# A change to a kernel

A Trainium2 kernel in raw Bass. Each change is traced through the code before it is run; then its result is given, and at the end why.

## The inputs

From the reference program:

~~~python
D_MODEL = 1024
BATCH = 1
SEQ = 1024
DEPTH = 1
DEC_BATCH = 1
DEC_SEQ = 32
PAST_LEN = 256
CHUNK = 64
A_HEADS = 8
A_DK = 128
A_DV = 128
A_WIDTH = A_HEADS * A_DK
POOL_WINDOWS = (2, 4, 8, 16)
POOL_GROUPS = 4
POOL_GDIM = 128
B_WIDTH = POOL_GROUPS * POOL_GDIM
POOL_BUF = max(POOL_WINDOWS) - 1
D_FF = 2816
PLE_DIM = 256
IN_WIDTH = 4 * A_WIDTH + B_WIDTH + 2 * D_MODEL
IN_SPLITS = (A_WIDTH, 2 * A_WIDTH, 3 * A_WIDTH, 4 * A_WIDTH,
             4 * A_WIDTH + B_WIDTH, 4 * A_WIDTH + B_WIDTH + D_MODEL)
N_NORMS = 8
EPS = 1e-6
kernel_name = 'hgrn2_pool_macaron_streaming_step'
_drawn_inputs = setup_inputs
def setup_inputs(seed: int = 0) -> dict:
    key = jax.random.key(seed)
    ks = jax.random.split(key, 24)
    def nrm(k, shape, scale):
        return jax.random.normal(k, shape, jnp.float32) * scale
    return {
        'x_prompt': nrm(ks[0], (BATCH, SEQ, D_MODEL), 1.0),
        'x_sample': nrm(ks[1], (DEC_BATCH, DEC_SEQ, D_MODEL), 1.0),
        'p_prompt': nrm(ks[2], (DEPTH, BATCH, SEQ, PLE_DIM), 1.0),
        'p_sample': nrm(ks[3], (DEPTH, DEC_BATCH, DEC_SEQ, PLE_DIM), 1.0),
        'state_hgrn': nrm(ks[4], (DEPTH, DEC_BATCH, A_HEADS, A_DK, A_DV), 0.5),
        'state_pool': nrm(ks[5], (DEPTH, DEC_BATCH, POOL_BUF, B_WIDTH), 1.0),
        'norm_gains': 1.0 + nrm(ks[6], (DEPTH, N_NORMS, D_MODEL), 0.02),
        'lb_logits': nrm(ks[7], (DEPTH + 1, A_WIDTH), 0.1),
        'w_ffn1_gu': nrm(ks[8], (DEPTH, D_MODEL, 2 * D_FF), D_MODEL ** -0.5),
        'w_ffn1_down': nrm(ks[9], (DEPTH, D_FF, D_MODEL), D_FF ** -0.5),
        'w_in': nrm(ks[10], (DEPTH, D_MODEL, IN_WIDTH), D_MODEL ** -0.5),
        'a_gnorm': 1.0 + nrm(ks[11], (DEPTH, A_DV), 0.02),
        'w_a_up': nrm(ks[12], (DEPTH, A_WIDTH, D_MODEL), A_WIDTH ** -0.5),
        'w_pool': nrm(ks[13], (DEPTH, POOL_GROUPS, POOL_GDIM, POOL_GDIM), POOL_GDIM ** -0.5),
        'pool_scale': 1.0 + nrm(ks[14], (DEPTH, B_WIDTH), 0.1),
        'w_b_up': nrm(ks[15], (DEPTH, B_WIDTH, D_MODEL), B_WIDTH ** -0.5),
        'w_out': nrm(ks[16], (DEPTH, D_MODEL, D_MODEL), D_MODEL ** -0.5),
        'w_ffn2_gu': nrm(ks[17], (DEPTH, D_MODEL, 2 * D_FF), D_MODEL ** -0.5),
        'w_ffn2_down': nrm(ks[18], (DEPTH, D_FF, D_MODEL), D_FF ** -0.5),
        'w_ple_proj': nrm(ks[19], (DEPTH, PLE_DIM, D_MODEL), PLE_DIM ** -0.5),
        'w_ple_gate': nrm(ks[20], (DEPTH, D_MODEL, D_MODEL), D_MODEL ** -0.5),
    }
def setup_inputs(seed=0):
    import zlib
    import numpy as np
    out = dict(_drawn_inputs(seed))
    spreads = {}
    factors = {}
    for name, (base, spread) in spreads.items():
        noise = np.random.default_rng([zlib.crc32(name.encode()), seed]).standard_normal(out[name].shape)
        drawn = base * np.exp(spread * noise) if base else spread * noise
        out[name] = __import__('jax').numpy.asarray(drawn.astype(out[name].dtype))
    for name, factor in factors.items():
        out[name] = (out[name] * factor).astype(out[name].dtype)
    return out
~~~

## The kernel

This version passes the check below. Parts that the changes do not touch are left out, as marked.

~~~python
from contextlib import ExitStack
import concourse.bass as bass
from concourse import mybir
ALU = mybir.AluOpType
ACT = mybir.ActivationFunctionType
F32 = mybir.dt.float32
F16 = mybir.dt.float16
BF16 = mybir.dt.bfloat16
U8 = mybir.dt.uint8
AX_X = mybir.AxisListType.X
P = 128
D_MODEL, SEQ, DEC_SEQ, D_FF = 1024, 1024, 32, 2816
# ... lines 13 to 17 left out
KF = D_FF // P
# ... lines 19 to 23 left out
C = 64
NC = (T + C - 1) // C
TP = NC * C
PT = SEQ // C
# ... lines 28 to 65 left out
HG_PIECES = (["vT"] * 3 + ["kT"] * 3 + ["L32"] * 2 + ["L16"] * 2 + ["D16"] * 2
             + ["P"] * 5 + ["OT"] * 3 + ["O"] * 4)
HG_LAST = (["vT"] * 3 + ["OT"] * 3 + ["kT"] * 3 + ["L32"] * 2 + ["L16"] * 2 + ["D16"] * 2
           + ["P"] * 5 + ["O"] * 4)
POOL_ORDER = (3, 2, 0, 1)
HEAD_UNITS = ((4, 5, 2, 3), (2, 3, -4, -3), (6, 7, 4, 5), (-4, -3, -2, -1))
TOK_TILES = [(0, 4), (4, 7), (7, 9)]
# ... lines 73 to 95 left out
def y_tiles(q):
    tiles, m0 = [], 0
    for name in Y_STAGES[q]:
# ... lines 99 to 104 left out
        for i, kind in enumerate(s["kinds"]):
            tiles += [(name, i, pos, m0 + t // step, g)
                      for pos, (t, g) in enumerate(jobs_of(name, kind)) if t % step == step - 1]
# ... lines 108 to 126 left out
GATE_BUFS = 4
# ... lines 128 to 130 left out
def y_adds(q, m, g):
    tiles = [(m2, g2) for _, _, _, m2, g2 in y_tiles(q)]
    before = tiles[:tiles.index((m, g)) + 1]
    return q * (KD - 1) * G + sum(m2 > 0 for m2, _ in before)
# ... lines 135 to 139 left out
class Plan:
    def __init__(self):
        uses = [0] * 8
# ... lines 143 to 190 left out
    def unit(self, name, i, u, kind=None):
# ... lines 192 to 223 left out
    def piece(self, head, kind, r):
        if isinstance(head, int) and head == HEADS:
            return 5 + r, HEADS * (len(HG_PIECES) // 4) + (self.hg_base[5 + r] - 1)
        order = HG_LAST if isinstance(head, int) and head == HEADS - 1 else HG_PIECES
        n = order.index(kind) + r
        b = 4 + n % 4
        left_out = b > 4 and not (isinstance(head, int) and head == 0 and kind != "O")
        return b, head * (len(HG_PIECES) // 4) + (self.hg_base[b] + n // 4 - left_out)
# ... lines 232 to 236 left out
        kind = s["kinds"][i] if isinstance(i, int) else "M"
# ... lines 238 to 241 left out
        b, uses = self.job(name, i, jobs_of(name, kind).index((t, G - 1)))
# ... lines 243 to 273 left out
    def inc(self, ins, k=1):
# ... lines 275 to 288 left out
def build(nc, xT, pT, weights, cols, lbT, consts, masks, inv_count, state_in, pool_in,
          out_x, out_states, out_pools):
    plan = Plan()
    with ExitStack() as ctx:
        def sb(name, shape, dt):
            return ctx.enter_context(nc.sbuf_tensor(name, shape, dt))
        def sem(name):
            return ctx.enter_context(nc.semaphore(name))
        ops = sb("ops", [P, 2, PRODUCTS, KH, 2 * N], F16)
        hid = sb("hid", [P, KF, G, 2 * N], F16)
# ... lines 299 to 311 left out
        bank = [ctx.enter_context(nc.psum_tensor(f"bank{b}", [P, 512], F32)) for b in range(8)]
# ... lines 313 to 317 left out
        spill = nc.dram_tensor("spill", (4, P, 2, FOLDS, 2 * N), F16, kind="Internal").ap()
# ... lines 319 to 359 left out
        def square_buf(q, n):
            return bank[LAST_BANKS + n % 2][:, 0:N] if q in (0, 2) else pair_buf[:, n % 2, :]
# ... lines 362 to 364 left out
        def rinv(c):
            return bank[norm_bank(c)][:, 0:N]
# ... lines 367 to 425 left out
        vtok = area[:, 10 * TP:10 * TP + 9 * P]
        ktok = area[:, 10 * TP + 9 * P:10 * TP + 18 * P]
# ... lines 428 to 433 left out
        osq = ktok
        R0 = area[:, 10 * TP + 18 * P + TP:10 * TP + 18 * P + TP + 512]
        def orow(head, j):
            if j == 8:
                return work[0:C, 18 * P + 4 * N:19 * P + 4 * N]
# ... lines 439 to 447 left out
        mask_raw = u1[:, 0:3 * C]
# ... lines 449 to 468 left out
        bank_full = [sem(f"bank_full{b}") for b in range(8)]
        bank_read = [sem(f"bank_read{b}") for b in range(8)]
# ... lines 471 to 474 left out
        x_loaded = [[sem(f"x_loaded{g}_{n}") for n in range(SQUARE_PARTS)] for g in range(G)]
# ... lines 476 to 539 left out
        def load_x(eng, g):
            for n, (ks, x) in enumerate(xhalves(0, g)):
# ... lines 542 to 552 left out
        def freed_sem(b):
            return {None: unit_used, "sums": wsum_ready, "ready": unit_ready, "scaled": scaled}[b] if b not in range(8) else bank_full[b]
        @block.sync
        def _(sp):
# ... lines 557 to 593 left out
            def load_folds(name, f, j, k):
                b, uses = plan.product(name, DOWN_PAIRS * j - 1, k, 1) if j else plan.product(
                    UPS[f][1], STAGES[UPS[f][1]]["pairs"] - 1, k, 1)
                sp.wait_ge(bank_full[b], uses + 1)
# ... lines 598 to 601 left out
            for name in ORDER:
# ... lines 603 to 669 left out
                for q in (0, 2):
                    if name == Y_STAGES[q][1]:
                        pairs = Y_STAGES[q][0]
                        for k in (2, 3, 4):
                            b, uses = plan.product(pairs, STAGES[pairs]["pairs"] - 1, k, 1)
                            sp.wait_ge(bank_full[b], uses + 1)
# ... lines 676 to 680 left out
            for g in range(G):
                for n, ks in enumerate(parts_of(UPDATE_PARTS[3])):
# ... lines 683 to 686 left out
        def _(pool):
# ... lines 688 to 732 left out
            def pads():
                last = "ffn1_last"
                b, uses = plan.job(last, 0, G * len(STAGES[last]["ks"]) - 1)
                pool.wait_ge(bank_full[b], uses + 1)
# ... lines 737 to 741 left out
                nc.gpsimd.memset(smask.rearrange("p (c t) -> p c t", t=C)[:, :, 0], 0.0).then_inc(pads_set, 1)
# ... lines 743 to 773 left out
        def _(pe):
# ... lines 775 to 777 left out
            def turn(name, i, kind, rhs, ready=None, hooks=None, order=None, ts=None):
# ... lines 779 to 781 left out
                for pos, (t, g) in enumerate(jobs_of(name, kind)):
# ... lines 783 to 786 left out
                    for k in range(s["ks"][t]):
# ... lines 788 to 796 left out
                        out = bank[b][:, 0:N]
# ... lines 798 to 801 left out
                        if end:
                            mm.then_inc(bank_full[b], 1)
# ... lines 804 to 811 left out
            def pair(name, p, ready=None, hooks=None, rhs=None):
                kh = kh_of(name, p) if isinstance(p, int) else KH
                rhs = rhs or (lambda k, e, kk, w: ops[:, e, k, kk, w * N:(w + 1) * N])
                for k in range(PRODUCTS):
                    slot = plan.slot(name, OP_SLOT + k)
                    for e in range(2):
# ... lines 818 to 823 left out
                        out = bank[b][:, 0:N]
# ... lines 825 to 833 left out
                        mm.then_inc(bank_full[b], 1)
# ... lines 835 to 893 left out
            def piece(head, kind, r, fill):
                b, uses = plan.piece(head, kind, r)
                take(b, uses)
                fill(b).then_inc(bank_full[b], 1)
            def head_transposes(head, kind, src):
                for r, (j0, j1) in enumerate(TOK_TILES):
                    def fill(b, j0=j0, j1=j1):
                        for j in range(j0, j1):
                            w = min(P, TP - j * P)
                            last = nc.tensor.transpose(bank[b][0:w, (j - j0) * P:(j - j0 + 1) * P],
                                                       src[:, j * P:j * P + w], ident)
                        return last
                    piece(head, kind, r, fill)
            def score_part(kind, kk, qq, c):
                keys, queries = kk[:, c * C:(c + 1) * C], qq[:, c * C:(c + 1) * C]
                if kind == "L32":
                    return keys[:, 0:32], queries[:, 32:C]
# ... lines 911 to 913 left out
            def head_scores(head, kind, kk, qq):
                wide = C if kind == "D16" else 32
                for r, (c0, c1) in enumerate([(0, PT), (PT, NC)]):
                    def fill(b, c0=c0, c1=c1):
                        for c in range(c0, c1):
                            h0, at = C * (c % 2), (c - c0) // 2 * wide
                            keys, queries = score_part(kind, kk, qq, c)
                            out = bank[b][h0:h0 + keys.shape[1], at:at + wide]
# ... lines 922 to 925 left out
                    piece(head, kind, r, fill)
            def head_updates(head, rs):
                banks = [plan.piece(head, "P", r) for r in rs]
                for b, uses in banks:
                    take(b, uses)
                for n in range(len(P_CHUNKS[rs[0]])):
                    for r, (b, _) in zip(rs, banks):
                        c = P_CHUNKS[r][n]
                        h0, j = C * (c % 2), c // 2
                        mm = nc.tensor.matmul(bank[b][:, n * P:(n + 1) * P],
                                              ktok[h0:h0 + C, j * P:(j + 1) * P],
                                              vtok[h0:h0 + C, j * P:(j + 1) * P], start=True, stop=True)
                        if n == len(P_CHUNKS[r]) - 1:
                            mm.then_inc(bank_full[b], 1)
            def head_outputs(head):
                pe.wait_ge(chain_ready, head + 1)
                for r, (j0, j1) in enumerate(O_PAIRS):
                    def fill(b, j0=j0, j1=j1):
                        for j in range(j0, j1):
                            w = min(P, TP - j * P)
                            nc.tensor.matmul(bank[b][0:w, (j - j0) * P:(j - j0 + 1) * P], att[0:w, j * P:j * P + w],
                                             vtok[0:w, j * P:(j + 1) * P],
                                             start=(j == j0), stop=True, skip_group_check=True)
                        for c in range(max(2 * j0, 1), min(2 * j1, NC)):
                            h0, n = C * (c % 2), c // 2 - j0
                            last = nc.tensor.matmul(bank[b][h0:h0 + C, n * P:(n + 1) * P],
                                                    W[5][:, c * C:(c + 1) * C], Sn(c - 1 if c < PT else S_IN),
                                                    start=False, stop=True, skip_group_check=True)
                        return last
                    piece(head, "O", r, fill)
            def output_transposes(turn_head, head):
                for r in range(len(O_PAIRS)):
                    b, uses = plan.piece(head, "O", r)
                    pe.wait_ge(bank_read[b], uses + 1)
                for r, (j0, j1) in enumerate(TOK_TILES):
                    def fill(b, j0=j0, j1=j1):
                        for j in range(j0, j1):
                            w = min(P, TP - j * P)
                            last = nc.tensor.transpose(bank[b][:, (j - j0) * P:(j - j0) * P + w],
                                                       orow(head, j)[0:w, :], ident[0:w, 0:w])
                        return last
                    piece(turn_head, "OT", r, fill)
# ... lines 968 to 978 left out
            def head_hooks(h):
# ... lines 980 to 982 left out
                return [{
                    (1, 1): [lambda: values(h), lambda: head_transposes(hh, "vT", V)] + (norms if last else []),
                    (2, 1): [lambda: operands(hh, 1), lambda: head_transposes(hh, "kT", W[3])],
# ... lines 986 to 1046 left out
        def _(act):
# ... lines 1048 to 1063 left out
            def prep(name, i, *us):
                s = STAGES[name]
                for u in us:
# ... lines 1067 to 1073 left out
                    nc.scalar.activation(tmp, raw(slot), ACT.Copy, scale=WS).then_inc(unit_scaled, 1)
                    act.wait_ge(unit_scaled, n)
                    nc.scalar.activation(high(slot), tmp, ACT.Copy).then_inc(unit_high, 1)
            def squares(p, g):
                for part, ks in enumerate(parts_of(SQUARE_PARTS)):
# ... lines 1079 to 1087 left out
            def h_high(p, g, parts=range(PARTS)):
                n = G * p + g
                for part in parts:
                    k0, k1 = part * PART, (part + 1) * PART
                    act.wait_ge(hfull_ready, PARTS * n + part + 1)
                    nc.scalar.activation(h_part(p, g, k0, k1, 0), hq(p, g)[:, k0:k1, :], ACT.Copy)\
                        .then_inc(hhi_ready, 1)
            def silus(f, ns):
                pairs = [pos for pos, (t, _) in enumerate(jobs_of(UPS[f][0], "G")) if t % 2 == 0]
                for n in ns:
# ... lines 1098 to 1102 left out
                    act.wait_ge(bank_full[b], uses + 1)
                    nc.scalar.activation(pair_buf[:, n % 2, :], bank[b][:, 0:N], ACT.Silu, scale=1.0 / WS)\
                        .then_inc(bank_read[b], 1)
            def scale(name, p):
                per = 2 if "passes" in STAGES[name] else 1
                kh = kh_of(name, p) if isinstance(p, int) else KH
                for n, u in enumerate((0, 2, 1, 3)):
# ... lines 1110 to 1114 left out
                    nc.scalar.activation(raw(slot, kh), raw(src, kh), ACT.Copy, scale=WS).then_inc(scaled, 1)
            SOURCE = {0: (scaled, 1), 1: (scaled, 3), 2: (wsum_ready, 2), 3: (wsum_ready, 3),
                      4: (wsum_ready, 1), 5: (wsum_ready, 4), 6: (scaled, 4)}
            def to_high(name, p, ks, freed):
                for k in ks:
# ... lines 1120 to 1126 left out
                    nc.scalar.activation(high(slot, kh), weight_source(name, k, kh), ACT.Copy).then_inc(whi_ready, 1)
# ... lines 1128 to 1143 left out
            def t_high(p, n, at, es=range(2)):
                for g in {2: (0, 1), 3: (0, 1), 1: (2,)}.get(n, ()) if p == 1 else ():
                    act.wait_ge(x_saved[g], saves(1, g))
                for e in es:
                    act.wait_ge(t_summed, 8 * p + at[e])
                    nc.scalar.activation(t_op(n, e, 0), t_sum_of(p, n, e), ACT.Copy).then_inc(t_hi, 1)
# ... lines 1150 to 1215 left out
            def hidden_highs(f, i, odd):
# ... lines 1217 to 1221 left out
                for e in range(2):
                    act.wait_ge(full_ready, full_count(f, i, e))
                    nc.scalar.activation(hidden(i + 2, e)[:, :, 0:N], full_tile(odd, e).rearrange("p (g n) -> p g n", g=2),
                                         ACT.Copy).then_inc(full_high, 1)
            def even_high_half(f, kk, tiles):
# ... lines 1227 to 1230 left out
                nc.scalar.activation(fold_buf(0, kk)[:, :, 0:N], tiles[0][:, :, 0, :], ACT.Copy).then_inc(even_high, 1)
            def odd_high_half(f, kk, m, tiles):
# ... lines 1233 to 1236 left out
                if isinstance(kk, int) and kk == FOLDS - 1:
                    b, uses = plan.product(UPS[f][1], KF - 3, 1, 1)
                    act.wait_ge(bank_full[b], uses + 1)
                buf = fold_buf(m, kk)
                if m == 1:
                    nc.scalar.activation(buf[:, :, 0:N], tiles[0][:, :, 1, :], ACT.Copy).then_inc(odd_high, 1)
                else:
                    nc.scalar.activation(buf[:, :, :, 0:N], tiles[2], ACT.Copy).then_inc(odd_high, 1)
# ... lines 1245 to 1254 left out
            def odd_store(f, kk, m):
# ... lines 1256 to 1260 left out
                dst = spill[2:4, :, :, kk, :] if isinstance(kk, int) else spill[2:4, :, :, bass.ds(kk, 1), :].rearrange(
                    "j p e a c -> j p e (a c)")
                act.dma_start(dst.rearrange("j p e c -> p e j c"), fold_buf(2, kk)).then_inc(spilled[2], 16)
# ... lines 1264 to 1270 left out
            def evac_y(q, name, i, pos, m, g):
# ... lines 1272 to 1275 left out
                act.wait_ge(bank_full[b], uses + 1)
                ins = square_y(q, m, g, bank[b][:, 0:N], 1.0 / WS)
                if m:
                    ins.then_inc(ysq_ready, 1)
                nc.scalar.activation(y_tile(q, g, m), bank[b][:, 0:N], ACT.Copy, scale=gain(2 * q + 1, m))\
                    .then_inc(bank_read[b], 1)
            def summed_y(q, m, g):
# ... lines 1283 to 1287 left out
                nc.scalar.activation(y, y, ACT.Copy, scale=gain(2 * q + 1, m)).then_inc(y_gained, 1)
# ... lines 1289 to 1323 left out
            def down(q):
# ... lines 1325 to 1343 left out
                def evac(tiles):
                    for tile in tiles:
                        evac_y(q, *tile)
                        for name, i, us in after.get(tile[:3], []):
                            prep(name, i, *us)
                if q == 1:
                    evac(before[:1])
                    for g in range(G):
                        load_back(act, q, g)
                    evac(before[1:])
# ... lines 1354 to 1356 left out
                evac(last[0])
# ... lines 1358 to 1360 left out
                evac(last[1][:AHEAD[q]])
                squares(q + 1, 0)
                evac(last[1][AHEAD[q]:])
                for g in range(1, G):
# ... lines 1365 to 1388 left out
                    evac(after_g[:AHEAD_FULL])
                    squares(q + 1, g)
                    h_high(q + 1, g - 1)
                    evac(after_g[AHEAD_FULL:])
# ... lines 1393 to 1403 left out
            def head0_tile(t, g):
                b, uses = plan.head0_job(t, g)
                act.wait_ge(bank_full[b], uses + 1)
# ... lines 1407 to 1409 left out
            def wait_piece(head, kind, r):
                b, uses = plan.piece(head, kind, r)
                act.wait_ge(bank_full[b], uses + 1)
            def v_copy(g):
                b = head0_tile(0, g)
                nc.scalar.activation(gcols(V, g), bank[b][:, 0:N], ACT.Copy, scale=1.0 / WS).then_inc(bank_read[b], 1)
            def og_sigmoid(g):
                b = head0_tile(1, g)
                nc.scalar.activation(hidv[:, 0, g, :], bank[b][:, 0:N], ACT.Sigmoid, scale=1.0 / WS)\
                    .then_inc(sigmoid_ready, 1)
            def q_sigmoid(g):
                b = head0_tile(2, g)
                nc.scalar.activation(gcols(Q, g), bank[b][:, 0:N], ACT.Sigmoid, scale=1.0 / WS).then_inc(sigmoid_ready, 1)
            def f_sigmoid(g):
                b = head0_tile(3, g)
                nc.scalar.activation(gcols(K_, g), bank[b][:, 0:N], ACT.Sigmoid, scale=-1.0 / WS)\
                    .then_inc(bank_read[b], 1)
            def chained(name, p, k, e):
                b, uses = plan.product(name, p, k, e)
                act.wait_ge(bank_full[b], uses + 1)
                return b
            def chain_copies(name, p, k):
                for e in range(2):
                    b = chained(name, p, k, e)
                    nc.scalar.activation(chain_copy(k, e), bank[b][:, 0:N], ACT.Copy, scale=1.0 / WS)\
# ... lines 1435 to 1447 left out
            def orows(head):
                for r, (j0, j1) in enumerate(O_PAIRS):
                    b, _ = plan.piece(head, "O", r)
                    for j in range(j0, j1):
                        w = min(P, TP - j * P)
                        ins = nc.scalar.activation(orow(head, j)[0:w, :], bank[b][0:w, (j - j0) * P:(j - j0 + 1) * P],
                                                   ACT.Copy, scale=osum[0:w, j:j + 1])
                    ins.then_inc(bank_read[b], 1)
            def split_of(h):
                return hid[:, h, :, :] if isinstance(h, int) else hid[:, bass.ds(h, 1), :, :].rearrange(
                    "p a g n -> p (a g) n")
            def onorm_high(head, o):
                for r in range(len(TOK_TILES)):
                    b, uses = plan.piece(head + 1, "OT", r)
                    act.wait_ge(bank_read[b], uses + 1)
                nc.scalar.activation(split_of(head)[:, :, 0:N], o[:, 0:T].rearrange("p (g n) -> p g n", g=G), ACT.Copy)\
                    .then_inc(o_high, 1)
            def logf(head):
                act.wait_ge(k_ready, head + 1)
                if not (isinstance(head, int) and head == 0):
                    for r in range(2):
                        wait_piece(head - 1, "D16", r)
                nc.scalar.activation(W[2], K_, ACT.Ln, scale=-1.0, bias=one).then_inc(logf_ready, 1)
            def exp(out, in_, scale):
                nc.scalar.activation(out, in_, ACT.Exp, scale=scale).then_inc(exp_ready, 1)
            def exps_32(head):
                act.wait_ge(diff_ready, head * 4 + 1)
                exp(W[3], W[3], 1.0)
                act.wait_ge(diff_ready, head * 4 + 2)
                exp(halves(W[0], 64, False), halves(W[0], 64, False), -1.0)
                exp(halves(W[0], 64, True), halves(W[0], 64, True), 1.0)
            def exps_16(head):
                act.wait_ge(diff_ready, head * 4 + 3)
                exp(halves(W[1], 32, False), halves(W[1], 32, False), -1.0)
                exp(halves(W[1], 32, True), halves(W[1], 32, True), 1.0)
                act.wait_ge(diff_ready, head * 4 + 4)
                exp(W[4], W[2], -1.0)
                act.wait_ge(exp_ready, head * 9 + 6)
                exp(W[2], W[2], 1.0)
            def exps_decay(head):
                act.wait_ge(cum_ready, head + 1)
                exp(eg[:], GG.rearrange("p (c t) -> p c t", t=C)[:, :, C - 1], 1.0)
# ... lines 1490 to 1495 stand in the diff
                    b, _ = plan.piece(head, "O", r)
                    full = min(j1, PT // 2)
                    ins = nc.scalar.activation(osq[:, j0 * P:full * P], bank[b][:, 0:(full - j0) * P], ACT.Square)
                    if j1 > full:
                        ins = nc.scalar.activation(osq[0:C, full * P:j1 * P],
                                                   bank[b][0:C, (full - j0) * P:(j1 - j0) * P], ACT.Square)
                    ins.then_inc(osq_ready, 1)
            def state_load(head):
                if not (isinstance(head, int) and head == 0):
                    wait_piece(head - 1, "O", 3)
                else:
                    act.wait_ge(h_ready, PARTS * 2 * G)
                    act.wait_ge(pads_set, 4)
                    act.wait_ge(x_saved[G - 1], saves(1, G - 1))
                src = state_in[head] if isinstance(head, int) else state_in[
                    bass.ds(head, 1), :, :].rearrange("a k v -> k (a v)")
                act.dma_start(Sn(S_IN), src).then_inc(state_loaded, 16)
            def state_store(head):
                act.wait_ge(chain_ready, head + 1)
                for w, n in ((0, PT - 1), (1, S_OUT)):
                    dst = out_states[w, head] if isinstance(head, int) else out_states[
                        w, bass.ds(head, 1), :, :].rearrange("a k v -> k (a v)")
                    act.dma_start(dst, Sn(n)).then_inc(state_stored, 16)
            def head_turn(h, with_norm, u_turn=False):
                hh = h - 1
                p0, p1 = h * 2 - 2, h * 2 - 1
                freed0, freed1 = product_before("heads", p0), product_before("heads", p1)
                logf(hh)
                if with_norm:
                    orstd(h - 2)
                state_load(hh)
                if isinstance(h, int) and h == 1:
                    t_high(1, 4, (7, 8))
                if with_norm:
                    orows(h - 2)
                chain_copies("heads", p0, 0)
                if isinstance(h, int) and h == 1:
# ... lines 1533 to 1543 stand in the diff
                if u_turn:
                    onorm_high(h - 2, W[5])
                to_high("heads", p1, (0, 1), freed0)
                if u_turn:
                    for e in range(2):
                        u_copy(POOL_ORDER[0], p0, e)
                    u_stores(POOL_ORDER[0])
                else:
                    for e in range(2):
                        b = chained("heads", p0, 5, e)
                        nc.scalar.activation(gcols(V, 2 * e + 1), bank[b][:, 0:N], ACT.Copy, scale=1.0 / WS)\
                            .then_inc(bank_read[b], 1)
                to_high("heads", p1, (2,), freed0)
                exps_decay(hh)
                to_high("heads", p1, (3, 4), freed0)
                if not u_turn:
                    nc.scalar.preload_act_table_set("silu_and_others")
                chain_copies("heads", p1, 0)
                if u_turn:
                    sums_read("heads", p0, 3)
                    u_stores(POOL_ORDER[1])
                else:
                    sums_read("heads", p0, 3, 6)
                    og = og_slot(h)
                    nc.scalar.activation(og, og, ACT.Silu).then_inc(og_ready, 1)
                    act.wait_ge(operand_ready, hh * 8 + 8)
                    sums_read("heads", p0, 1, 5)
                    nc.scalar.activation(Q[:, 0:T], V[:, 0:T], ACT.Silu).then_inc(q_ready, 1)
                to_high("heads", p1, (5, 6), freed0)
                if u_turn:
                    prep("pools", 0, 0)
                    scale("gates", 0)
                    high0 = first_highs("gates")
                    def ahead(*ks):
                        high0(*ks)
                else:
# ... lines 1580 to 1605 left out
                else:
# ... lines 1607 to 1609 left out
                    for e in range(2):
                        b = chained("heads", p1, 5, e)
                        nc.scalar.activation(gcols(K_, 2 * e + 1), bank[b][:, 0:N], ACT.Sigmoid, scale=-1.0 / WS)\
# ... lines 1613 to 1617 left out
            def u_copy(j, p, e):
# ... lines 1619 to 1621 left out
                ins = nc.scalar.activation(U[j][:, UP + g * N:UP + g * N + end], bank[b][:, 0:end],
                                           ACT.Copy, scale=1.0 / WS)
                if end < N:
                    ins = nc.scalar.activation(U[j][:, US:US + DEC_SEQ], bank[b][:, end:N], ACT.Copy, scale=1.0 / WS)
                ins.then_inc(bank_read[b], 1)
                act.wait_ge(bank_read[b], plan.product("heads", p, 5, e)[1] + 1)
            def pooled_high(n):
# ... lines 1629 to 1631 left out
                nc.scalar.activation(pooled[j][:, :, 0:N], POOL_BUFS[n % 2][:, 0:T].rearrange("p (g n) -> p g n", g=G),
                                     ACT.Copy).then_inc(pooled_hi_ready, 1)
# ... lines 1634 to 1638 left out
            def mixed_high(t):
                for g in range(G):
                    b, uses = plan.job("pools", 0, t * G + g)
                    act.wait_ge(bank_full[b], uses + 1)
                    nc.scalar.activation(hid[:, MIX0 + POOL_ORDER[t], g, 0:N], bank[b][:, 0:N], ACT.Copy,
                                         scale=pscale(POOL_ORDER[t])).then_inc(mixed_hi_ready, 1)
            def gates():
                def gate_turn(m, dst_a, dst_b, last=False):
# ... lines 1647 to 1671 left out
                    for e in range(2):
                        b = chained("gates", m, 5, e)
                        nc.scalar.activation(dst_a[:, (2 * e + 1) * N:(2 * e + 2) * N], bank[b][:, 0:N],
# ... lines 1675 to 1695 left out
            def y_gain(n):
                _, _, _, m, g = y_tiles(3)[n]
                y = hidv[:, Y0 + m, g, :]
                nc.scalar.activation(y, y, ACT.Copy, scale=gain(7, m))
            def gate_sigmoids(ns):
                for n in ns:
                    name, i, pos, m, g = y_tiles(3)[n]
                    ba, uses_a = plan.job(name, i, pos - 1)
                    if n >= GATE_BUFS:
                        _, _, _, m2, g2 = y_tiles(3)[n - GATE_BUFS]
                        act.wait_ge(ysq_added, y_adds(3, m2, g2))
                    act.wait_ge(bank_full[ba], uses_a + 1)
                    nc.scalar.activation(gate_buf(n), bank[ba][:, 0:N], ACT.Sigmoid, scale=1.0 / WS)\
# ... lines 1709 to 1798 left out
        def _(dve):
# ... lines 1800 to 1833 left out
            def h_split(p, g):
                c = CALLS.index(("pre", p, g))
                def full(part):
# ... lines 1837 to 1840 left out
                for part in range(PARTS):
                    full(part)
# ... lines 1843 to 1853 left out
            def post(q, g, y=None, parts=None):
# ... lines 1855 to 1860 left out
                for n, ks in list(enumerate(parts_of(UPDATE_PARTS[q])))[parts or slice(None)]:
# ... lines 1862 to 1871 left out
            def down(q):
                before, last = seam_tiles(q)
                def add(ts):
                    for *_, m, g in ts:
# ... lines 1876 to 1933 left out
            def products(f, ns):
                name = UPS[f][0]
                pairs = [(pos, t, g) for pos, (t, g) in enumerate(jobs_of(name, "G")) if t % 2]
                for n in ns:
# ... lines 1938 to 1941 left out
                    dst, full = hid[:, t // 2, g, :], hidv[:, KF - 2 + t // 2, g, :]
                    dve.wait_ge(bank_read[ba], uses_a + 1)
                    dve.wait_ge(bank_full[b], uses + 1)
                    V_.scalar_tensor_tensor(out=full, in0=bank[b][:, 0:N], scalar=1.0 / WS, in1=s,
# ... lines 1946 to 1949 left out
                    step(V_.tensor_scalar(dst[:, 0:N], full, 1.0, None, ALU.mult))
                    V_.tensor_tensor(dst[:, N:2 * N], full, dst[:, 0:N], ALU.subtract).then_inc(hidden_ready, 1)
# ... lines 1952 to 1966 left out
            def pair(f, p, odd, between={}):
                name = UPS[f][1]
                def tile(k, e, partial=None):
# ... lines 1970 to 1973 left out
                    dve.wait_ge(bank_full[b], uses + 1)
                    return bank[b][:, 0:N], bank_read[b]
# ... lines 1976 to 2101 left out
            def down_pairs(q):
# ... lines 2103 to 2105 left out
                for p in range(pairs):
                    j, mp = divmod(p, DOWN_PAIRS)
                    def tile(k, e, partial=None):
# ... lines 2109 to 2112 left out
                        dve.wait_ge(bank_full[b], uses + 1)
                        return bank[b][:, 0:N], bank_read[b]
                    def dst(n, odd, e):
# ... lines 2116 to 2131 left out
                    for e in range(2):
                        src, read = tile(1, e, 0)
                        V_.tensor_tensor(dst(0, 0, e), src, s1(e), ALU.add).then_inc(read, 1)
# ... lines 2135 to 2148 left out
                    if p == DOWN_PAIRS + 1 and q == 0:
                        dve.wait_ge(masks_loaded, 16)
                        step(V_.tensor_copy(msk[:].rearrange("p m (r c) -> p m r c", c=C), mask_raw.rearrange(
                            "p (m c) -> p m c", m=3).unsqueeze(2).to_broadcast([P, 3, 512 // C, C])))
                    for e in range(2):
                        src, read = tile(4, e, 3)
                        V_.tensor_tensor(dst(1, 1, e), src, u3(e), ALU.add).then_inc(read, 1)
                    for e in range(2):
                        src, read = tile(5, e)
                        V_.tensor_tensor(dst(0, 1, e), src, u2(e), ALU.add).then_inc(read, 1)
                    for e in range(2):
                        src, read = tile(6, e)
                        V_.tensor_tensor(dst(1, 0, e), src, u3(e), ALU.add).then_inc(read, 1)
                    if j:
                        for n, ks in enumerate(((1, 5), (4, 6))):
# ... lines 2164 to 2175 left out
            def silu(t, dst, g, n):
                b, _ = plan.head0_job(t, g)
                dve.wait_ge(sigmoid_ready, n)
                V_.scalar_tensor_tensor(out=dst, in0=bank[b][:, 0:N], scalar=1.0 / WS, in1=dst,
                                        op0=ALU.mult, op1=ALU.mult).then_inc(bank_read[b], 1)
            def chain_sum(name, p, k, e, before, dst):
                b, uses = plan.product(name, p, before, e)
                dve.wait_ge(bank_read[b], uses + 1)
                b, uses = plan.product(name, p, k, e)
                dve.wait_ge(bank_full[b], uses + 1)
                parts = dst if isinstance(dst, list) else [(dst, 0, N)]
                for out, n0, n1 in parts:
                    ins = V_.scalar_tensor_tensor(out=out, in0=bank[b][:, n0:n1], scalar=1.0 / WS,
                                                  in1=chain_copy(before, e)[:, n0:n1], op0=ALU.mult, op1=ALU.add)
                ins.then_inc(bank_read[b], 1)
            def sums_a(name, p, dst):
                for e in range(2):
                    chain_sum(name, p, 1, e, 0, dst(2 * e))
            def sums_b_odd(name, p, dst):
                for e in range(2):
                    chain_sum(name, p, 3, e, 4, dst(2 * e + 1))
            def sums_b_even(name, p, dst):
                for e in range(2):
                    chain_sum(name, p, 6, e, 2, dst(2 * e))
            def own_sums(name, p, *ks):
                for k in ks:
                    for e in range(2):
                        b, uses = plan.product(name, p, k, e)
                        dve.wait_ge(bank_read[b], uses + 1)
            def evac(head, kind, r, f):
                b, uses = plan.piece(head, kind, r)
                dve.wait_ge(bank_full[b], uses + 1)
                if kind in ("L32", "L16", "D16"):
                    if kind != "L32":
                        b1, uses1 = plan.piece(head, "L32" if kind == "L16" else "L16", r)
                        dve.wait_ge(bank_read[b1], uses1 + 1)
                    n = 2 + 2 * ("L32", "L16", "D16").index(kind) + r
# ... lines 2213 to 2226 stand in the diff
                tail = PT // 2 * P
                def pairs(b):
                    for h0 in (0, C):
                        if kind == "L32":
                            ins = V_.tensor_copy(att_pairs(h0, h0 + 32)[:, :, h0 + 32:h0 + C],
                                                 b[h0:h0 + 32, 0:256].rearrange("p (j t) -> p j t", t=32))
                        elif kind == "L16":
                            for n in range(2):
                                t0 = 32 * n + 16
                                ins = V_.copy_predicated(
                                    att_pairs(h0, h0 + C)[:, :, h0 + t0:h0 + t0 + 16],
                                    msk[h0:h0 + C, 1, :].rearrange("p (j t) -> p j t", t=C)[:, :, t0:t0 + 16],
                                    b[h0:h0 + C, 0:256].rearrange("p (j n t) -> p j n t", n=2, t=16)[:, :, n, :])
                        else:
                            ins = V_.copy_predicated(att_pairs(h0, h0 + C)[:, :, h0:h0 + C],
                                                     msk[h0:h0 + C, 2, :].rearrange("p (j t) -> p j t", t=C),
                                                     b[h0:h0 + C, 0:512].rearrange("p (j t) -> p j t", t=C))
                    return ins
                def own(b):
                    if kind == "L32":
                        return V_.tensor_copy(att[0:32, tail + 32:tail + C], b[0:32, 0:32])
                    if kind == "D16":
                        return V_.copy_predicated(att[0:C, tail:TP], msk[0:C, 2, 0:C], b[0:C, 0:C])
                    for n in range(2):
                        t0 = 32 * n + 16
                        ins = V_.copy_predicated(att[0:C, tail + t0:tail + t0 + 16], msk[0:C, 1, t0:t0 + 16],
                                                 b[0:C, 16 * n:16 * n + 16])
                    return ins
                evac(head, kind, 0, pairs)
                evac(head, kind, 1, own)
            def chunks(a, w):
                return a.rearrange("p (b w) -> p b w", w=w)
            def halves(a, w, right):
                v = a.rearrange("p (b s w) -> p b s w", s=2, w=w // 2)
                return v[:, :, 1 if right else 0, :]
            def minus_ref(out, w, at):
# ... lines 2263 to 2276 left out
            def onorm(head, o):
                if not (isinstance(head, int) and head == 0):
                    dve.wait_ge(og_ready, head)
                for r, (j0, j1) in enumerate(TOK_TILES):
                    t0, t1 = j0 * P, min(j1 * P, T)
                    b, uses = plan.piece(head + 1, "OT", r)
                    dve.wait_ge(bank_full[b], uses + 1)
                    V_.scalar_tensor_tensor(out=o[:, t0:t1], in0=bank[b][:, 0:t1 - t0], scalar=anorm,
                                            in1=og_of(head)[:, t0:t1], op0=ALU.mult, op1=ALU.mult)\
                        .then_inc(bank_read[b], 1)
            def output_sums(head):
                for r, (j0, j1) in enumerate(O_PAIRS):
                    dve.wait_ge(osq_ready, head * len(O_PAIRS) + (r + 1))
                    full = min(j1, PT // 2)
                    ins = V_.tensor_reduce(osum[:, j0:full], osq[:, j0 * P:full * P].rearrange("p (j d) -> p j d", d=P),
                                           AX_X, ALU.add)
                    if j1 > full:
                        ins = V_.tensor_reduce(osum[0:C, full:j1], osq[0:C, full * P:j1 * P], AX_X, ALU.add)
                    ins.then_inc(osum_ready, 1)
            def onorm_low(head, o):
                s16 = hid[:, head, :, :] if isinstance(head, int) else hid[:, bass.ds(head, 1), :, :].rearrange(
                    "p a g n -> p (a g) n")
                dve.wait_ge(o_high, head + 1)
                V_.tensor_tensor(s16[:, :, N:2 * N], o[:, 0:T].rearrange("p (g n) -> p g n", g=G), s16[:, :, 0:N],
                                 ALU.subtract).then_inc(head_ready, 1)
            def operand(out, in0, head, n):
                dve.wait_ge(exp_ready, head * 9 + n)
                V_.tensor_tensor(out, out, in0, ALU.mult).then_inc(operand_ready, 1)
            def og_of(h):
                return hidv[:, h, :, :].rearrange("p g n -> p (g n)") if isinstance(h, int) else \
                    hidv[:, bass.ds(h, 1), :, :].rearrange("p a g n -> p (a g n)")
            def u_part(j):
                def dst(g):
                    end = min((g + 1) * N, SEQ) - g * N
                    parts = [(U[j][:, UP + g * N:UP + g * N + end], 0, end)]
                    return parts + ([(U[j][:, US:US + DEC_SEQ], end, N)] if end < N else [])
                return dst
            def in_tokens(a):
                return lambda g: gcols(a, g)
            def head_turn(h, with_norm, u_turn=False):
                hh = h - 1
                p0, p1 = h * 2 - 2, h * 2 - 1
                if u_turn:
                    a0, b0, a1, b1 = (u_part(j) for j in POOL_ORDER)
                else:
                    a0, b0, a1, b1 = in_tokens(V), in_tokens(og_of(h)), in_tokens(K_), in_tokens(V)
                dve.wait_ge(logf_ready, hh + 1)
                V_.tensor_tensor_scan(GG, smask, W[2], 0.0, ALU.mult, ALU.add).then_inc(cum_ready, 1)
                if isinstance(h, int) and h == 1:
                    t_lows(1, 4)
                    dve.wait_ge(t_ready, 14)
                if not (isinstance(h, int) and h == 1):
                    sums_b_even("heads", h * 2 - 3, in_tokens(V))
                dve.wait_ge(cum_ready, hh + 1)
                v = chunks(GG, C)
# ... lines 2332 to 2338 stand in the diff
                    t_lows(1, 1)
                minus_ref(W[1], 32, 15)
                minus_ref(W[2], 16, 7)
                operand(halves(W[0], 64, False), halves(K_, 64, False), hh, 2)
                if not (isinstance(hh, int) and hh == 0):
                    dve.wait_ge(q_ready, hh)
# ... lines 2345 to 2351 stand in the diff
                    for r in range(len(TOK_TILES)):
                        b, uses = plan.piece(hh, "OT", r)
                        dve.wait_ge(bank_read[b], uses + 1)
                sums_b_odd("heads", p0, b0)
                evac_scores(hh, "L32")
                operand(W[4], K_, hh, 6)
                operand(W[2], Q, hh, 7)
                if u_turn:
                    onorm_low(h - 2, W[5])
                evac_scores(hh, "L16")
                sums_b_even("heads", p0, b0)
                evac_scores(hh, "D16")
                operand(W[5], Q, hh, 9)
                dve.wait_ge(exp_ready, hh * 9 + 8)
                dve.wait_ge(state_loaded, hh * 16 + 16)
                if not (isinstance(hh, int) and hh == 0):
                    dve.wait_ge(state_stored, hh * 32)
                for rs in ((0, 1), (2, 3), (4,)):
                    if rs[0] == 2:
                        sums_a("heads", p1, a1)
                    for r in rs:
                        b, uses = plan.piece(hh, "P", r)
                        dve.wait_ge(bank_full[b], uses + 1)
                    for c in sorted(c for r in rs for c in P_CHUNKS[r]):
                        r = next(r for r in rs if c in P_CHUNKS[r])
                        b, uses = plan.piece(hh, "P", r)
                        n = P_CHUNKS[r].index(c)
                        src = bank[b][:, n * P:(n + 1) * P]
                        if c == 0:
                            ins = V_.tensor_copy(Sn(0), src)
                        elif c < PT:
                            ins = V_.scalar_tensor_tensor(out=Sn(c), in0=Sn(c - 1), scalar=eg[:, c:c + 1], in1=src,
                                                          op0=ALU.mult, op1=ALU.add)
                        else:
                            ins = V_.scalar_tensor_tensor(out=Sn(S_OUT), in0=Sn(S_IN), scalar=eg[:, c:c + 1],
                                                          in1=src, op0=ALU.mult, op1=ALU.add)
# ... lines 2388 to 2414 left out
            def pooling(n, p, *ks, between=None):
# ... lines 2416 to 2424 left out
                else:
# ... lines 2426 to 2429 left out
                    for k in range(steps):
                        dst = bufs[k % 2]
                        step(V_.tensor_tensor(dst[:, 2 * m - 1:end], src[:, 2 * m - 1:end], src[:, m - 1:end - m], ALU.add))
                        src, m = dst, 2 * m
# ... lines 2434 to 2448 left out
            def mixed_low(t):
                for g in range(G):
                    n = t * G + g
                    b, uses = plan.job("pools", 0, n)
                    dst = hid[:, MIX0 + POOL_ORDER[t], g, :]
                    dve.wait_ge(mixed_hi_ready, n + 1)
                    V_.scalar_tensor_tensor(out=dst[:, N:2 * N], in0=bank[b][:, 0:N], scalar=pscale(POOL_ORDER[t]),
                                            in1=dst[:, 0:N], op0=ALU.mult, op1=ALU.subtract).then_inc(bank_read[b], 1)
# ... lines 2457 to 2461 left out
            def gated(m, t, g, s):
# ... lines 2463 to 2468 left out
                dve.wait_ge(bank_full[b], uses + 1)
                V_.scalar_tensor_tensor(out=s, in0=bank[b][:, 0:N], scalar=1.0 / WS, in1=s,
                                        op0=ALU.mult, op1=ALU.mult).then_inc(bank_read[b], 1)
                return lambda: dve.wait_ge(bank_read[b], uses + 1)
            def join(a, s, dst):
                step(V_.tensor_tensor(a, a, s, ALU.add))
                step(V_.tensor_scalar(dst[:, 0:N], a, 1.0, None, ALU.mult))
                V_.tensor_tensor(dst[:, N:2 * N], a, dst[:, 0:N], ALU.subtract).then_inc(mixed_ready, 1)
# ... lines 2477 to 2507 left out
            def joins(m, a, s, dst):
                there = []
                for g in range(G):
                    there.append(gated(m, 1, g, s(g)))
                    if g == 1:
                        there[0]()
                        join(a(0), s(0), dst(0))
                for g in range(1, G):
                    there[g]()
                    join(a(g), s(g), dst(g))
# ... lines 2518 to 2522 left out
            for g in range(2):
                for n, ks in enumerate(parts_of(SQUARE_PARTS)):
# ... lines 2525 to 2562 left out
            def gated_product(n):
# ... lines 2564 to 2567 left out
                dve.wait_ge(bank_full[b], uses + 1)
                V_.scalar_tensor_tensor(out=hidv[:, Y0 + m, g, :], in0=bank[b][:, 0:N],
                                        scalar=1.0 / WS, in1=gate_buf(n),
                                        op0=ALU.mult, op1=ALU.mult).then_inc(bank_read[b], 1)
            def gated_add(n):
                *_, m, g = y_tiles(3)[n]
                add_square(3, m, g)
            def gated_products(ns):
                for n in ns:
                    gated_product(n)
                    *_, m, g = y_tiles(3)[n]
# ... lines 2579 to 2589 left out
def kernel(x_prompt, x_sample, p_prompt, p_sample, state_hgrn, state_pool, norm_gains, lb_logits,
# ... lines 2591 to 2644 left out
    cols = np.concatenate([by_partition(norm_gains[0]), by_partition(a_gnorm[0]), by_partition(pool_scale[0]),
                           np.full((P, 1), EPS, f32), np.ones((P, 1), f32)], axis=1)
    s, t = np.arange(P)[:, None] % C, np.arange(C)[None, :]
    masks = np.stack([(s < 32) & (t >= 32),
                      (s // 32 == t // 32) & (s % 32 < 16) & (t % 32 >= 16),
                      (s // 16 == t // 16) & (s <= t)], axis=1).astype(f32).reshape(P, 3 * C)
# ... lines 2651 to 2676 left out
~~~

## The check

Each version is built for the chip and then run in the instruction-level simulator with its race detector on. The run must end, and the outputs must be finite and agree with the reference within bounds. A version can fail by a data race, a semaphore race, a deadlock, NaN or inf, wrong values, a read of memory that it has not written, or a refusal by the build. The simulator fills memory that was never written with NaN and refuses most reads of bytes that still belong to an earlier tile. The race detector takes semaphore waits and drains, with what follows from them, as order. Queue order serves between TensorE's matmuls and transposes, except in the row-tile case below; on another engine it does not order a compute instruction's write after an earlier compute instruction's read, whatever the distance. It also counts as data races, when nothing orders them, two engines on one PSUM bank and 32-partition quadrant, reads included; two matmuls from different row tiles of one tiling mode into one bank and quadrant; and two Pool instructions in which different Q7 cores both read or both write the same 16 partitions, the cores being counted from each operand's start partition. A wait on an engine's compute instruction covers its earlier compute instructions. Most reads of SBUF or PSUM bytes last written under another tensor's name are refused, padding included.

## Change 1, to the kernel above

~~~diff
--- before.py
+++ after.py
@@ -1490,6 +1490,16 @@
                 if isinstance(head, int) and head == HEADS - 1:
                     act.wait_ge(head_ready, head)
                 exp(W[5], GG, 1.0)
+            def by_tokens(head, kind, dst):
+                for r, (j0, j1) in enumerate(TOK_TILES):
+                    wait_piece(head, kind, r)
+                    b, _ = plan.piece(head, kind, r)
+                    full = min(j1, PT // 2)
+                    ins = nc.scalar.activation(dst[:, j0 * P:full * P], bank[b][:, 0:(full - j0) * P], ACT.Copy)
+                    if j1 > full:
+                        ins = nc.scalar.activation(dst[0:C, full * P:j1 * P],
+                                                   bank[b][0:C, (full - j0) * P:(j1 - j0) * P], ACT.Copy)
+                    ins.then_inc(bank_read[b], 1)
             def osquares(head):
                 for r, (j0, j1) in enumerate(O_PAIRS):
                     wait_piece(head, "O", r)
@@ -1533,11 +1543,13 @@
                     first_highs("heads")(4)
                     t_high(1, 1, (1, 3))
                 exps_32(hh)
+                by_tokens(hh, "vT", vtok)
                 if isinstance(h, int) and h == 1:
                     first_highs("heads")(5, 6)
                 else:
                     to_high("heads", p0, (5, 6), product_before("heads", h * 2 - 3))
                 chain_copies("heads", p0, 2)
+                by_tokens(hh, "kT", ktok)
                 exps_16(hh)
                 chain_copies("heads", p0, 4)
                 scale("heads", p1)
@@ -2213,14 +2225,6 @@
                     V_.tensor_copy(mark[:, n:n + 1], mark[:, 0:1])
                 f(bank[b]).then_inc(bank_read[b], 1)
                 return b, uses
-            def evac_tok(head, kind, dst):
-                def copy(b, j0, j1):
-                    if j1 == 9:
-                        V_.tensor_copy(dst[:, j0 * P:8 * P], b[:, 0:(8 - j0) * P])
-                        return V_.tensor_copy(dst[0:C, 8 * P:9 * P], b[0:C, (8 - j0) * P:(9 - j0) * P])
-                    return V_.tensor_copy(dst[:, j0 * P:j1 * P], b[:, 0:(j1 - j0) * P])
-                for r, (j0, j1) in enumerate(TOK_TILES):
-                    evac(head, kind, r, lambda b: copy(b, j0, j1))
             def att_pairs(p0, p1):
                 return att[p0:p1, 0:PT // 2 * P].rearrange("p (j t) -> p j t", t=P)
             def evac_scores(head, kind):
@@ -2332,7 +2336,9 @@
                 V_.tensor_tensor(chunks(W[3], C), v[:, :, C - 1:C].to_broadcast([P, NC, C]), v, ALU.subtract)\
                     .then_inc(diff_ready, 1)
                 minus_ref(W[0], 64, 31)
-                evac_tok(hh, "vT", vtok)
+                for r in range(len(TOK_TILES)):
+                    b, uses = plan.piece(hh, "vT", r)
+                    dve.wait_ge(bank_full[b], uses + 1)
                 sums_a("heads", p0, a0)
                 operand(W[3], K_, hh, 1)
                 if isinstance(h, int) and h == 1:
@@ -2345,7 +2351,6 @@
                 operand(halves(W[0], 64, True), halves(Q, 64, True), hh, 3)
                 if u_turn:
                     onorm(h - 2, W[5])
-                evac_tok(hh, "kT", ktok)
                 operand(halves(W[1], 32, False), halves(K_, 32, False), hh, 4)
                 operand(halves(W[1], 32, True), halves(Q, 32, True), hh, 5)
                 if u_turn:
~~~

### Trace

1. The diff, hunk by hunk.
 - ACT gains `by_tokens(head, kind, dst)`: per `TOK_TILES` entry it waits `bank_full[b]`, copies the bank to `dst`, and increments `bank_read[b]`.
 - ACT's `head_turn` calls it for vT/`vtok` after `exps_32(hh)`, and for kT/`ktok` after `chain_copies("heads", p0, 2)`, before `exps_16`.
 - DVE loses `evac_tok`.
 - DVE's vT copies become three bare `bank_full` waits in the same place.
 - DVE's kT copies go, and their waits with them.

2. Shapes. `PT // 2` = 8. Tiles (0,4) and (4,7) give full = 4 and 7, so one copy of 512 or 384 columns. Tile (7,9) gives full = 8: `dst[:, 896:1024]` from `bank[:, 0:128]`, then `dst[0:64, 1024:1152]` from `bank[0:64, 128:256]`. These are the slices of the removed code. For j = 8 the transpose writes w = min(128, 1088 - 1024) = 64 rows, so partitions 64 to 127 are not read. `vtok` and `ktok` are 9*P wide. ScalarE may read PSUM and write SBUF, and `osquares` has the same form with `ACT.Square`. A Copy with default scale changes no value; the Trainium skill (ScalarE: Activation LUTs) says copy is in every table set, so no set is missing it.

3. Banks for an ordinary head. vT n = 0,1,2 gives banks 4,5,6. kT n = 3,4,5 gives 7,4,5. L32 gives 6,7; L16 4,5; D16 6,7; P 4,5,6,7,4; OT 5,6,7; O 4,5,6,7. Each old DVE increment is replaced by exactly one ACT increment, on the last copy of the piece, so counts are unchanged.

4. Can PE read `vtok` or `ktok` before ACT has written them? `head_updates` takes P banks, whose preceding D16/L16 reads are DVE's, while the token copies are now ACT's. The order can come from the direct successors. vT r0 in bank 4 is followed by kT r1, vT r1 in 5 by kT r2, vT r2 in 6 by L32 r0, kT r0 in 7 by L32 r1, kT r1 in 4 by L16 r0, kT r2 in 5 by L16 r1. `piece` calls `take(b, uses)` before each fill, so PE has met all six ACT increments before the first P matmul. The body of `take` is left out; its (bank, uses) arguments are those by which the other ACT evacuations are released. The last ACT copy carries the increment and a wait on it covers the earlier one. `head_outputs` comes later still.

5. The last head uses `HG_LAST`: vT 4,5,6; OT 7,4,5; kT 6,7,4; L32 5,6; L16 7,4; D16 5,6. vT successors are OT r1, OT r2, kT r0. kT successors are L32 r1 (bank 6), L16 r0 (bank 7), L16 r1 (bank 4). All precede P. That closes as well.

6. Does ACT overwrite tokens that PE still reads? `vtok` of hh-1 is last read in `head_outputs(hh-1)`, whose O pieces precede vT of hh in PE order. ACT's wait on `bank_full` of vT therefore covers them. `ktok` of hh-1 is read even earlier, by `head_updates`.

7. `osq = ktok` is a second tenant. ACT writes it in `osquares`, and DVE reads it in `output_sums`. Formerly DVE both read and overwrote it; now ACT overwrites it. Is DVE's reduction of hh-1 ordered before ACT's kT copy? `ins.then_inc(osum_ready, 1)` is on the reduction. ACT runs `orstd(h - 2)` and `orows(h - 2)` earlier in the turn, the latter with `scale=osum[...]`. The body of `orstd` is left out. A second chain exists in print: DVE's `output_sums` of the previous head, if placed in the previous DVE turn, precedes the `diff_ready` increments that `exps_32` waits for. Its call line is among those left out too, but `orows` consuming the processed `osum` needs the reduction finished on either layout. Forward, `osquares` waits for O, after PE's reads of `ktok`.

8. Semaphore race on `bank_read`? The increments of one bank now alternate ACT and DVE. For bank 4: O r0 of hh-1 (ACT `orows`), vT r0 (ACT), kT r1 (ACT), L16 r0 (DVE). Each next increment follows a `bank_full` that PE raises only after `take` of the preceding read, so no two are concurrent. DVE's wait on `bank_read[b1]` for L32 r0 (bank 6) follows vT r2's ACT increment through PE's take and L32's `bank_full`. Same-bank access by ACT and DVE is separated likewise.

9. What did the removed DVE waits protect? The vT waits keep `sums_a("heads", p0, a0)` from overwriting V, which the vT transposes read; they are retained. The kT wait stood before `operand(halves(W[1], 32, False), ..., hh, 4)`. That operand waits `exp_ready >= 9*hh + 4`, which comes from `exps_16`, issued after ACT's kT copies, and a wait on that ACT instruction covers the earlier waits. DVE remains ordered behind the kT transposes before any later write. W[3] is next written in the next turn.

10. Deadlock, ordinary turn. ACT's vT wait needs PE hook (1,1) of pair p0. Products 0 and 1 use highs already issued, as (5,6) come later. `exps_32` needs diffs 1 and 2, which DVE issues before its vT waits. ACT's kT wait needs hook (2,1), where `operands(hh, 1)` needs DVE's `operand(W[3], K_, hh, 1)`: that needs exp 1 (done), and `sums_a`, which needs product 1 and the chain copy of product 0 (done). kT r1 needs vT r0's read, already issued on ACT. No cycle.

11. Deadlock, last turn. kT r1 in bank 7 needs OT r0 read by DVE's `onorm`. That follows operands 2 and 3, which need `exps_32` (done), with `q_ready` and `og_ready` from earlier turns. OT r1 in bank 4 needs vT r0's read on ACT, placed before. The O reads needed by `output_transposes` come from `orows`, also earlier. No cycle.

12. First turn, h = 1. `t_lows(1, 1)` on DVE stood before the old kT copy, but after `operand(W[3])`. Could ACT's `ktok` write now overtake a read of a t sum placed there? `t_sum_of` is left out, so the address is unknown; no printed line puts it in `ktok`. ACT has passed `x_saved[G - 1]` and `pads_set` in `state_load`. DVE's older work is covered by `diff_ready`.

13. Symbolic heads: `wait_piece` and `plan.piece` are already called with them. Names `vtok`, `ktok`, `wait_piece` and `TOK_TILES` are in scope when `by_tokens` is called. No printed call to `evac_tok` remains.

14. Weighing: the riskiest new access is ACT's write to `ktok` over `osq`, closed by ACT's dependence on the finished `osum` in `orstd`/`orows`. The PE reads are closed by the successors' `take`. The remaining doubt is the unseen layout at the first head. The forecast is a pass.

Verdict before the run: it passes the check (chance of passing: 85 in 100).

### Result

The version passed the check. It also gave the right result on a Trainium2 chip.

## Why change 1 passed

A near version failed with a data race:

~~~text
RaceCondition: Single-core race (core 0)
WRITE(hid) without proper synchronization with prior op READ(hid) which is PE instruction #6117, but this WRITE is only synchronized with PE instructions through #6104.
Prior Instruction I-5463 :  PE Matmult wait:S[bank_read4]>=62 out=[dt.float32@bank4_set:[[512, 128], [1, 128]]] in=[dt.float32@cst_set:[[256, 128], [1, 128]], dt.float32@hid_set+8448:[[23232, 128], [1, 128]]] start_tensor_calc=True stop_tensor_calc=True is_transpose=True tile_size=(128, 128) tile_position=(0, 0) 
[cut]
~~~

From that version to this one:

~~~diff
--- before.py
+++ after.py
@@ -2337,4 +2337,7 @@
                     .then_inc(diff_ready, 1)
                 minus_ref(W[0], 64, 31)
+                for r in range(len(TOK_TILES)):
+                    b, uses = plan.piece(hh, "vT", r)
+                    dve.wait_ge(bank_full[b], uses + 1)
                 sums_a("heads", p0, a0)
                 operand(W[3], K_, hh, 1)
~~~

The riskiest point is V. The vT transposes on TensorE read it, and `sums_a("heads", p0, a0)` on DVE overwrites it, because `a0` is `in_tokens(V)` in an ordinary turn. The old DVE copies in `evac_tok` carried `dve.wait_ge(bank_full[b], uses + 1)` through `evac`, so they also held back that write. Moving the copies to ACT takes those waits away. The passing version puts back three bare waits, `b, uses = plan.piece(hh, "vT", r)` then `dve.wait_ge(bank_full[b], uses + 1)`.

The near version lacked exactly them. Its message reports a write to `hid` against a PE transpose #6117 that reads `hid_set+8448` into `bank4`, with the writer synchronized only through #6104. The writer is not named; likely it is `sums_a`, whose own waits reach only product 1. The `hid` row is 23232 fp32 words, or 22 blocks of 1056. 8448 is 8 blocks, just past the `og_of` blocks 0 to 7. In an ordinary head vT r0 goes to bank 4, which fits.

The rule is the checker's: a write after another engine's read needs a semaphore order.

The kT waits need no stand-in. `operand(..., hh, 4)` waits for `exps_16`, which ACT issues after its own kT waits. TensorE meets the new ACT copies through `take` on the successor pieces.

The trace in hindsight. The forecast was right. Step 9 decided it: it named the retained vT waits as what keeps `sums_a` off V, and it closed the dropped kT waits through `exp_ready`. The near run bears out the first half. The bank tables of steps 3 to 5 recount correctly, `HG_LAST` included. Step 4 rested on the left-out body of `take`, step 7 on `orstd` and the call of `output_sums`, step 10 on left-out hook and product code, and step 12 on `t_sum_of`. The pass settles those doubts for the checker in this build. The chip run gave the right result.

To carry over. When PSUM copies move from one engine to another, list each later write of the old engine that their `bank_full` waits also ordered after TensorE's reads of the source. Keep a wait for each one that no other chain covers.
